# A change to a kernel

A Trainium2 kernel in Tile. Each change is traced through the code before it is run; then its result is given, and at the end why.

## The inputs

From the reference program:

~~~python
D_MODEL = 1024
BATCH = 1
SEQ = 1024
DEPTH = 2
N_MIXERS = 2
GDN_HEADS = 8
GDN_HEAD_DIM = 128
GDN_DIM = GDN_HEADS * GDN_HEAD_DIM
GDN_CONV = 4
GDN_CHUNK = 64
S5_DIM = D_MODEL
S5_GROUP = 16
S5_GROUPS = S5_DIM // S5_GROUP
S5_STATE = 64
S5_CHUNK = 128
XA_HEADS = 4
XA_HEAD_DIM = 128
XA_DIM = XA_HEADS * XA_HEAD_DIM
MEM_LEN = 256
D_FF = 4 * D_MODEL
MIX_DIM = GDN_DIM + XA_DIM
GDN_IN = 4 * GDN_DIM + 2 * GDN_HEADS + XA_DIM
S5_IN = S5_DIM + XA_DIM
DN_ALPHA = (2 * DEPTH) ** 0.25
DN_BETA = (8 * DEPTH) ** -0.25
LN_EPS = 1e-5
RMS_EPS = 1e-6
N_GDN_LAYERS = (DEPTH + N_MIXERS - 1) // N_MIXERS
N_S5_LAYERS = DEPTH // N_MIXERS
kernel_name = "hybrid_gdn_s5_memxattn_deepnorm"
~~~

The reference program's inputs, by name, type and shape:

~~~text
x: float32 [1, 1024, 1024]
mem: float32 [1, 256, 1024]
w_kv_mem: float32 [2, 1024, 1024]
w_o: float32 [2, 1536, 1024]
ln1_g: float32 [2, 1024]
ln1_b: float32 [2, 1024]
ln2_g: float32 [2, 1024]
ln2_b: float32 [2, 1024]
mlp_w1: float32 [2, 1024, 4096]
mlp_w2: float32 [2, 4096, 1024]
gdn_w_in: float32 [1, 1024, 4624]
gdn_conv_w: float32 [1, 4, 3072]
gdn_a_log: float32 [1, 8]
gdn_dt_bias: float32 [1, 8]
gdn_norm_g: float32 [1, 128]
s5_w_in: float32 [1, 1024, 1536]
s5_a_re: float32 [1, 64, 64]
s5_a_im: float32 [1, 64, 64]
s5_b_re: float32 [1, 64, 64, 16]
s5_b_im: float32 [1, 64, 64, 16]
s5_c_re: float32 [1, 64, 16, 64]
s5_c_im: float32 [1, 64, 16, 64]
s5_log_dt: float32 [1, 64]
s5_d: float32 [1, 1024]
s5_w_glu: float32 [1, 1024, 1024]
s5_b_glu: float32 [1, 1024]
~~~

## The kernel

This version passes the check below. Parts that the changes do not touch are left out, as marked.

~~~python
import math
from contextlib import ExitStack
import numpy as np
import concourse.bass as bass
import concourse.tile as tile
from concourse import mybir
from concourse.masks import make_identity
F32 = mybir.dt.float32
F32R = mybir.dt.float32r
AF = mybir.ActivationFunctionType
ALU = mybir.AluOpType
AX = mybir.AxisListType
P = 128
T = 1024
D = 1024
KT = D // P
HALF = 512
# ... lines 18 to 20 left out
def f32(ap):
    return ap.bitcast(F32)
class Trunk:
# ... lines 24 to 33 left out
        self.ps = ctx.enter_context(tc.tile_pool(name="ps", bufs=1, space=bass.MemoryType.PSUM))
# ... lines 35 to 46 left out
    def settle(self, first, last, reach=0.0, ahead=15.0, passes=1, margin=0.0, late=0.0, hold=1e3, stay=(0.0, 0.0), turn_=0.0):
        E = mybir.EngineType
# ... lines 49 to 53 left out
        before = set().union(*[uses(i) for i in traced[:k0]])
# ... lines 55 to 92 left out
        for x, i in enumerate(ins):
            new, big, shared = [], 1, i.engine in (E.DVE, E.Pool)
# ... lines 95 to 138 left out
        after, then = [[] for _ in ins], [[] for _ in ins]
# ... lines 140 to 144 left out
        held, next_ = {}, [[] for _ in ins]
# ... lines 146 to 156 left out
        sets = [{AF.Exp: 0, AF.Tanh: 0, AF.Sin: 1, AF.Gelu_apprx_tanh: 2, AF.Sigmoid: 3}.get(i.func) if i.opcode == "Activation" else None for i in ins]
# ... lines 158 to 161 left out
        for _ in range(passes):
# ... lines 163 to 178 left out
            for t in turn:
                held = sum(1 for nm in users if self.home[nm][:2] == t and nm in before)
# ... lines 181 to 183 left out
            def room(x):
# ... lines 185 to 193 left out
            ready, wait = [0.0] * n, [len(d | f) for d, f in zip(deps, follow)]
# ... lines 195 to 269 left out
    def price(self, i, big):
        E = mybir.EngineType
# ... lines 272 to 283 left out
        if i.engine == E.PE:
# ... lines 285 to 289 left out
            part = i.outs[0].bass_ap.ap[0][1] / P
# ... lines 291 to 296 left out
        if i.engine == E.Activation:
            bank = self.home.get(i.ins[0].bass_ap.tensor.name, "s")[0] == "ps"
# ... lines 299 to 315 left out
    def tile(self, tag, shape, dt=F32, nm="t"):
        self.uid += 1
        t = self.sp.tile(shape, dt, tag=tag, name=f"{nm}_{self.uid}", bufs=self.TAGS[tag])
        self.home[t.tensor.name] = "sp", tag, self.TAGS[tag]
        return t
    def psum(self, tag="mm", nm="ps", shape=(P, HALF)):
        self.uid += 1
        t = self.ps.tile(list(shape), F32, tag=tag, name=f"{nm}_{self.uid}", bufs=self.BANKS[tag])
        self.home[t.tensor.name] = "ps", tag, self.BANKS[tag]
        return t
    def load_raw(self, src, nm="raw"):
        r = self.tile("raw", [P, 1024], F32, nm)
        self.nc.sync.dma_start(r, src)
        return r
    def load_split(self, src, tag, nm):
        nc = self.nc
        r = self.load_raw(src, nm + "r")
        hi = self.tile(tag, [P, 1024], F32R, nm + "h")
        lo = self.tile(tag, [P, 1024], F32R, nm + "l")
        nc.scalar.copy(hi, r)
        nc.vector.tensor_tensor(lo, r, f32(hi), op=ALU.subtract)
        return hi, lo
    def load_split2(self, src, tag, nm):
        nc = self.nc
        r = self.load_raw(src, nm + "r")
        out = []
        for c in range(2):
            hi = self.tile(tag, [P, HALF], F32R, nm + "h")
            lo = self.tile(tag, [P, HALF], F32R, nm + "l")
            s = r[:, c * HALF:(c + 1) * HALF]
            nc.scalar.copy(hi, s)
            nc.vector.tensor_tensor(lo, s, f32(hi), op=ALU.subtract)
            out.append((hi, lo))
        return out
    def mm3(self, ps, a, b, start, stop, onto=False):
        mm = self.nc.tensor.matmul
        mm(ps, a[0], b[0], start=start, stop=False, skip_group_check=onto)
        mm(ps, a[0], b[1], start=False, stop=False, skip_group_check=onto)
        mm(ps, a[1], b[0], start=False, stop=stop, skip_group_check=onto)
    def new_xT(self):
        return [self.new_half(h) for h in range(2)]
    def new_half(self, h):
        return tuple(self.tile("xT", [P, KT, HALF], F32R, f"xT{p}{h}") for p in "hl")
    def proj_half(self, w, xT, h, nm, banks=("mm",)):
        self.proj += 1
        ps = self.psum(banks[self.proj % len(banks)], nm)
        for k in range(KT):
            t, c = (w[k // 4], k % 4) if isinstance(w, list) else (w, k)
            c = slice(c * P, (c + 1) * P)
            self.mm3(ps, (t[0][:, c], t[1][:, c]), (xT[h][0][:, k, :], xT[h][1][:, k, :]), k == 0, k == KT - 1)
        return ps
    def proj_fm(self, src, xT, evac, nm, banks=("mm",)):
# ... lines 368 to 412 left out
        t = self.tile("xT", [P, 4, 1024], dt, nm)
# ... lines 414 to 465 left out
        ps = self.psum("pa", "xt", (P, 4, P))
# ... lines 467 to 472 left out
        for hi, lo in outs:
# ... lines 474 to 479 left out
        hi, lo = xT[tau // 4]
# ... lines 481 to 489 left out
            t = [self.tile("w1", [P, 2, HALF], F32R, "xB") for _ in range(4)]
            return [t[0:2], t[2:4]]
        t = self.tile("xT", [P, 2, 4, HALF], F32R, "xB")
# ... lines 493 to 503 left out
        hi = self.tile(tag, [P, HALF], F32R, nm + "h")
        lo = self.tile(tag, [P, HALF], F32R, nm + "l")
        nc.scalar.copy(hi, s)
        nc.vector.tensor_tensor(lo, s, f32(hi), op=ALU.subtract)
# ... lines 508 to 510 left out
        o = self.tile("h4", [P, HALF], F32, "hid") if self.home[x.tensor.name][0] == "ps" else x
# ... lines 512 to 523 left out
            A11 = self.tile("h4", [P, HALF], F32, "hid")
# ... lines 525 to 533 left out
        p1 = self.tile("h3", [P, HALF], F32, "p1")
# ... lines 535 to 548 left out
    def mlp_weights(self, i, n, more):
# ... lines 550 to 560 left out
        A21, A22 = (self.tile("h4", [P, HALF], F32, "w1r") for _ in range(2))
        for c, o in enumerate((A21, A22)):
            self.nc.sync.dma_start(o, self.a["w1"][i, 2 * n + 1][:, c * HALF:(c + 1) * HALF])
        new = lambda nm: self.tile("h3", [P, HALF], F32, nm)
# ... lines 565 to 572 left out
        O = {}
# ... lines 574 to 581 left out
    def mlp_pair(self, n, O, B, ahead, held):
        nc = self.nc
        V = nc.vector
        new = lambda nm: self.tile("h3", [P, HALF], F32, nm)
        X = {1: "11", 2: "21", 3: "22", 4: "n4", 5: "t1", 6: "t2", 7: "t3"}
        go = lambda m, ps, start: self.block(ps, O[m], B[X[m]], start)
# ... lines 588 to 656 left out
    def mlp_first(self, i, B, ahead, side):
        held = []
        self.layer = i
        O = self.mlp_weights(i, 0, not ahead)
        for n in range(16):
            nxt = self.mlp_weights(i, n + 1, n + 1 >= 4) if n < 15 else None
            self.mlp_pair(n, O, B, ahead, held)
            O = nxt
# ... lines 665 to 668 left out
        self.sets = [("mm", "mm", "pi", "po"), ("pa", "pa", "pa", "sc")]
# ... lines 670 to 678 left out
    def mlp_round(self, i, r, pairs, xd, acc, side):
# ... lines 680 to 684 left out
        r1, r2, t2 = self.quad(F32, "wr"), [], []
        for j, n in enumerate(pairs):
            if j == 4:
                r1.append(self.tile("raw", [P, 1024], F32, "wr"))
            w2(n, 0, r1[j])
        def source(m, j, n):
# ... lines 691 to 693 left out
                r2.append(self.tile("w1" if j < 4 else "raw", [P, 1024], F32, "wr"))
                w2(n, 1, r2[j])
            if m == 6:
                sub(r1[j][:, L], r1[j][:, R], r1[j][:, L])
                t2.append(acc["t2"][:, j] if j < 4 else self.tile("h4", [P, HALF], F32, "t2"))
# ... lines 699 to 706 left out
        left = {1: 0, 2: 1, 3: 6, 4: 2, 5: 3, 6: 4, 7: 5}
        into = {1: 0, 6: 1, 2: 0, 7: 3, 5: 3, 4: 2, 3: 1}
        held, fresh = {}, {0, 1, 2, 3}
        if "t2" not in acc:
            acc["t2"] = self.tile("xT", [P, 4, HALF], F32, "t2")
        for at, m in enumerate((1, 2, 6, 5, 7, 3, 4)):
            own, onto = at % 2, m in (6, 7, 4, 3)
            if not onto:
                held[own] = [self.psum(t, f"q{m}") for t in self.sets[own]]
            bank = held[own]
            for j, n in enumerate(pairs):
                s = self.tile("h3", [P, HALF], F32, "hr")
# ... lines 719 to 731 left out
                    x = self.tile("h4", [P, HALF], F32, "xr")
# ... lines 733 to 738 left out
    def operand(self, s, nm):
        nc = self.nc
        hi = self.tile("h2", [P, HALF], F32R, nm + "h")
        lo = self.tile("h1", [P, HALF], F32R, nm + "l")
        nc.scalar.copy(hi, s)
        nc.vector.tensor_tensor(lo, s, f32(hi), op=ALU.subtract)
        return hi, lo
# ... lines 746 to 750 left out
            r = self.tile("raw", [P, 1024], F32, "hr")
# ... lines 752 to 756 left out
                    both = self.tile("w1", [P, 2, HALF], F32R, "hk")
                    hi, lo = both[:, 0], both[:, 1]
                else:
                    hi, lo = (self.tile(("h3", "h4")[x], [P, HALF], F32R, "hk") for x in range(2))
# ... lines 761 to 785 left out
        early = self.tile("h1", [P, 3 * P], F32, "early")
# ... lines 787 to 798 left out
        self.bd = self.tile("h4", [P, 8, 64], F32, "bd")
        self.iv = self.tile("h4", [P, HALF], F32, "iv")
        self.zi = self.tile("h4", [P, 8, 64], F32, "zi")
# ... lines 802 to 814 left out
    def load_xT(self, wba, wt, part):
        nc = self.nc
        rows = self.x_rows
        raw = [t[:, n, :] for t in rows for n in range(4)]
        wr = self.tile("raw", [P, 1024], F32, "wir")
# ... lines 820 to 825 left out
        first = {0: slice(0, 256), 1: slice(256, 512), 3: slice(512, 1024)}
# ... lines 827 to 838 left out
        xT = self.new_xT()
        w0 = [self.tile("w1", [P, 1024], F32R, "wi" + "hl"[n]) for n in range(2)]
# ... lines 841 to 873 left out
    def gdn_load_x(self):
        nc = self.nc
        wba = self.tile("h1", [P, KT * 16], F32, "wba")
        wt = self.tile("h1", [P, KT, 2, 16], F32R, "wbah")
        ba = self.tile("h1", [P, 8, 16], F32, "ba")
        pt = self.psum("pa", "bat", (P, 8, 32))
        pss = [self.psum(("po", "sc")[h], "ba") for h in range(2)]
        def part(h, xT, k):
            ps = pss[h]
            nc.tensor.matmul(ps[:32, :], wt[:, k].rearrange("p s c -> p (s c)"), xT[h][0][:, k, :], start=k == 0, stop=False)
            nc.tensor.matmul(ps[:16, :], wt[:, k, 0, :], xT[h][1][:, k, :], start=False, stop=k == KT - 1)
        xT, w0 = self.load_xT(wba, wt, part)
# ... lines 886 to 890 left out
            bt = self.tile("h1", [P, HALF], F32, "baT")
# ... lines 892 to 902 left out
    def gates(self, ba):
        nc = self.nc
        G = lambda n: self.small.pop().rearrange("p (t h) -> p t h", t=8)
# ... lines 906 to 917 left out
        tmp = self.tile("h1", [P, 4, 8, 8], F32, "tmp")
# ... lines 919 to 946 left out
        gs = self.tile("h1", [P, P], F32, "gcT")
        gr = self.tile("h1", [P, 2, 8, 4], F32, "gcr")
# ... lines 949 to 963 left out
    def conv_silu(self, m, xT, outs, tag, w=None):
# ... lines 965 to 967 left out
        def evac(h, ps):
            b = h * HALF
            nc.scalar.copy(cv[:, 3 + b:3 + b + HALF], ps)
            o = outs[h]
            w = self.cw[:, m, :]
            nc.scalar.activation(o, ps, AF.Copy, scale=w[:, 3:4])
            for j in range(3):
                nc.vector.scalar_tensor_tensor(o, cv[:, b + j:b + j + HALF], w[:, j:j + 1], o, op0=ALU.mult, op1=ALU.add)
            th = self.tile(tag, [P, HALF], F32, "th")
            nc.scalar.activation(th, o, AF.Tanh, scale=0.5)
            nc.vector.scalar_tensor_tensor(o, th, 1.0, o, op0=ALU.add, op1=ALU.mult)
# ... lines 979 to 991 left out
    def gdn_keys(self, h, xT, w=None):
# ... lines 993 to 1013 left out
        kd = self.tile("h1", [P, 4, P], F32, "kd")
# ... lines 1015 to 1021 left out
        n = self.tile("h1", [P, 4, P], F32, "NT")
# ... lines 1023 to 1037 left out
    def gdn_inverse_(self, h0):
        nc = self.nc
        V, G = nc.vector, nc.gpsimd
        X = self.tile("h5", [P, HALF], F32, "X1")
        Y = self.tile("h5", [P, HALF], F32, "X2")
# ... lines 1043 to 1064 left out
        T21 = Y[:, 64:128].rearrange("p (i c) -> p i c", i=8)
        V.tensor_tensor(wv, bc(T8[:, 1], 2), bc(Z, 1), op=ALU.mult)
        V.tensor_reduce(T21, wv, axis=AX.X, op=ALU.add)
# ... lines 1068 to 1109 left out
    def gdn_invert_tiles(self, h):
# ... lines 1111 to 1114 left out
        bank = lambda: self.psum("pi", "iv", (P, 8, 64))
        mm = lambda *a: nc.tensor.matmul(*a, start=True, stop=True)
        flat = lambda x: x.rearrange("p t c -> p (t c)")
        copy = (nc.scalar.copy, V.tensor_copy)
        nm = self.tile("h4", [P, HALF], F32, "nm")
# ... lines 1120 to 1123 left out
        for hf in range(2):
# ... lines 1125 to 1132 left out
        ps = bank()
# ... lines 1134 to 1142 left out
        ps, pt = bank(), self.psum("pa", "iv", (P, 8, 64))
# ... lines 1144 to 1148 left out
        TT = self.TT[h] = [self.tile("h3", [P, 4, P], F32, "iv") for _ in range(2)]
        V.tensor_copy(v0, ps[:, 0:4])
        for hf in range(2):
# ... lines 1152 to 1155 left out
        ps, pt = bank(), self.psum("pa", "iv", (P, 8, 64))
# ... lines 1157 to 1159 left out
        x = self.tile("h4", [P, 8, 64], F32, "x2")
# ... lines 1161 to 1163 left out
        ps = bank()
        for t in range(8):
            mm(ps[q[t % 2], t // 2], x[q[1], t], TT[t // 4][q[1], t % 4, q[1]])
        for hf in range(2):
# ... lines 1168 to 1182 left out
        d = self.tile("h2", [P, 4, P], F32, "Dq")
# ... lines 1184 to 1203 left out
    def gdn_gate(self, h, xT):
        nc = self.nc
        self.zs[h] = []
        def evac(hf, ps):
            th = self.tile("h2", [P, HALF], F32, "thz")
            nc.scalar.activation(th, ps, AF.Tanh, scale=0.5)
            zc = self.tile("h2", [P, HALF], F32, "zc")
            nc.scalar.copy(zc, ps)
            nc.vector.scalar_tensor_tensor(th, th, 1.0, zc, op0=ALU.add, op1=ALU.mult)
            self.zs[h].append(th)
        return self.proj_steps(self.a["w_in"][24 + h], xT, evac, "wz")
    def gdn_projections(self, h, xT):
# ... lines 1216 to 1221 left out
        self.qT[h] = [self.tile("h2", [P, HALF], F32, "qT") for _ in range(2)]
        self.qe[h] = []
        queries = self.conv_silu(h, xT, self.qT[h], "h2")
        for hf in range(2):
# ... lines 1226 to 1231 left out
        self.vT[h] = [self.tile("h2", [P, HALF], F32, "vT") for _ in range(2)]
        values = self.conv_silu(16 + h, xT, self.vT[h], "h2")
        gate = self.gdn_gate(h, xT)
        for hf in range(2):
# ... lines 1236 to 1242 left out
        for hf in range(2 * more):
# ... lines 1244 to 1246 left out
    def gdn_fill(self, h, xT, wait=0.0):
# ... lines 1248 to 1261 left out
    def gdn_recur(self, h):
# ... lines 1263 to 1267 left out
            kd = [self.tile("h3", [P, 4, P], F32, "kdl") for _ in range(2)]
# ... lines 1269 to 1271 left out
        for hf in range(2):
            nc.sync.dma_start(kd[hf], self.kdd[h, hf])
        S = None
        for hf in range(2):
            po = self.psum("po", "po", (P, 4, P))
            for t in range(4):
# ... lines 1278 to 1281 left out
                else:
# ... lines 1283 to 1286 left out
                    nc.tensor.matmul(po[:, t, :], qe[hf][:, t * P:(t + 1) * P], S, start=True, stop=False)
                    yield
                pe = self.psum("sc", "pe", (P, P))
# ... lines 1290 to 1292 left out
                yield
                if tt < 7:
                    pS = self.psum("sc", "pS", (P, P))
# ... lines 1296 to 1301 left out
                nc.tensor.matmul(po[:, t, :], at[:, tt, :], e, start=S is None, stop=True)
# ... lines 1303 to 1305 left out
                if t < 3:
                    yield
            so = self.sso[:, 4 * hf:4 * hf + 4, h]
            on = self.tile("h3", [P, 4, P], F32, "on")
            nc.scalar.copy(on, po)
# ... lines 1311 to 1317 left out
            yield
    def gdn_out_last(self):
        nc = self.nc
        while self.outs:
            h, hf, on = self.outs.pop()
            pt = self.psum("pi", "ot", (P, 4, P))
            for t in range(4):
                nc.tensor.transpose(pt[:, t, :], on[:, t, :], self.ident)
            oT = self.tile("h3", [P, 8, 64], F32, "oT")
            nc.vector.scalar_tensor_tensor(oT.rearrange("p s n -> p n s"), pt.rearrange("p t (n s) -> p (t n) s", s=8), self.ng,
                                           self.zs[h][hf].rearrange("p (n s) -> p n s", s=8), op0=ALU.mult, op1=ALU.mult)
            nc.sync.dma_start(self.cat[h * P:(h + 1) * P].rearrange("d (s n) -> d s n", s=8)[:, :, 64 * hf:64 * hf + 64], oT)
    def mem_kv(self, i, kv, front):
        nc = self.nc
        mh, ml = [], []
        for c in range(2):
            r = self.load_raw(self.a["memT"][:, c * 1024:(c + 1) * 1024], "mem")
            for q in range(2):
# ... lines 1336 to 1339 left out
                else:
                    hi = self.tile("h5" if front else "h2", [P, 2, 256], F32R, "memh")
                    lo = self.tile("h5" if front else "h2", [P, 2, 256], F32R, "meml")
                nc.scalar.copy(hi.rearrange("p k m -> p (k m)"), s)
                nc.vector.tensor_tensor(lo.rearrange("p k m -> p (k m)"), s, f32(hi.rearrange("p k m -> p (k m)")), op=ALU.subtract)
                mh.append(hi)
                ml.append(lo)
        q4 = self.quad(F32R, "kv")
        kh, kl = (x.rearrange("p (h m) -> p h m", h=4) for x in q4[0:2])
        vh, vl = (x.rearrange("p (m d) -> p m d", m=2) for x in q4[2:4])
        kv.extend((kh, kl, vh, vl))
        for h in range(4):
            two = not front and h % 2 == 0
            w = self.load_split2(self.a["wk"][i, h], "h3", "wk") if two else [self.load_split(self.a["wk"][i, h], "w1", "wk")]
            ps = self.psum("mm", "mk")
            for k in range(KT):
                v, c = (w[k // 4], k % 4) if two else (w[0], k)
                c = slice(c * P, (c + 1) * P)
                self.mm3(ps[:, :256], (v[0][:, c], v[1][:, c]), (mh[k // 2][:, k % 2, :], ml[k // 2][:, k % 2, :]), k == 0, k == KT - 1)
            nc.scalar.copy(kh[:, h, :], ps[:, :256])
            nc.vector.tensor_tensor(kl[:, h, :], ps[:, :256], f32(kh[:, h, :]), op=ALU.subtract)
            yield
        pv = [self.psum(b, "mv") for b in (("pi", "sc") if front else ("po", "sc"))]
        for c in range(4):
            w = self.load_split(self.a["wv"][i, c], "w1", "wv")
            for m in range(2):
                for j in range(2):
                    k = 2 * c + j
                    s, t = slice(j * HALF, (j + 1) * HALF), slice(m * P, (m + 1) * P)
                    self.mm3(pv[m], (mh[c][:, j, t], ml[c][:, j, t]), (w[0][:, s], w[1][:, s]), k == 0, k == KT - 1)
            if c == 3:
                for m in range(2):
                    nc.scalar.copy(vh[:, m, :], pv[m])
                    nc.vector.tensor_tensor(vl[:, m, :], pv[m], f32(vh[:, m, :]), op=ALU.subtract)
            yield
    def attend_q(self, src, xT, tags):
        nc = self.nc
        w = self.load_split(src, "w1", "wq")
        for hf in range(2):
            ps = self.proj_half(w, xT, hf, "wq")
# ... lines 1380 to 1386 left out
            nc.vector.tensor_tensor(lo, ps, f32(hi), op=ALU.subtract)
            yield hi, lo
    def attend_s(self, q, kv, h, tags, banks):
        nc = self.nc
        kh, kl = kv[:2]
        scale = P ** -0.5
        pp = []
        for c in range(2):
            ps = self.psum(banks[c], "sc", (P, 2, 256))
            for j in range(2):
                t = slice((2 * c + j) * P, (2 * c + j + 1) * P)
                self.mm3(ps[:, j, :], (q[0][:, t], q[1][:, t]), (kh[:, h, :], kl[:, h, :]), True, True)
            mx = self.tile("st", [P, 6], F32, "mx")
            nc.vector.tensor_reduce(mx[:, 0:2], ps, axis=AX.X, op=ALU.max)
            nc.vector.tensor_scalar(mx[:, 0:2], mx[:, 0:2], -scale, None, op0=ALU.mult)
            p = self.tile(tags[2], [P, 2, 256], F32, "p")
            for j in range(2):
                nc.scalar.activation(p[:, j, :], ps[:, j, :], AF.Exp, bias=mx[:, j:j + 1], scale=scale, accum_out=mx[:, 2 + j:3 + j])
            nc.vector.reciprocal(mx[:, 4:6], mx[:, 2:4])
            for j in range(2):
# ... lines 1407 to 1417 stand in the diff
            lo = self.tile(tags[4], [P, HALF], F32R, "pTl")
            nc.scalar.copy(hi, ps)
            nc.vector.tensor_tensor(lo, ps, f32(hi), op=ALU.subtract)
            pt.append((hi, lo))
        return pt
    def attend_v(self, pt, kv, h, hf, permute):
        vh, vl = kv[2:]
        ps = self.psum("mm", "pv")
        d = slice(h * P, (h + 1) * P)
        for m in range(2):
            self.mm3(ps, (vh[:, m, d], vl[:, m, d]), pt[m], m == 0, m == 1)
        self.keep_rows(8 + h, hf, ps, permute)
    def keep_rows(self, k, hf, ps, permute):
        nc = self.nc
        o = self.tile("h3", [P, 8, 64], F32, "ct")
        rows = self.cat[k * P:(k + 1) * P]
        if permute:
            nc.scalar.copy(o.rearrange("p s n -> p n s"), ps.rearrange("p (n s) -> p n s", s=8))
            nc.sync.dma_start(rows.rearrange("d (s n) -> d s n", s=8)[:, :, 64 * hf:64 * hf + 64], o)
        else:
            of = o.rearrange("p s n -> p (s n)")
            nc.scalar.copy(of, ps)
            nc.sync.dma_start(rows[:, hf * HALF:(hf + 1) * HALF], of)
    def out_proj(self, i, y, done, early):
        nc = self.nc
        tags = iter(["h2"] * 9 + ["h3"] * 7 + ["h4"] * 2)
        wk, hk = [], [[], [], []]
        def part(src, hi, lo, tag):
            r = self.tile(tag, [P, HALF], F32, "or")
            nc.sync.dma_start(r, src)
            nc.scalar.copy(hi, r)
            nc.vector.tensor_tensor(lo, r, f32(hi), op=ALU.subtract)
        def weights(j):
            wk.append([])
            for c in range(2):
                wk[j].append([self.tile(next(tags), [P, HALF], F32R, "ow") for _ in range(2)])
                part(self.a["w_o"][i, 5 + j][:, c * HALF:(c + 1) * HALF], *wk[j][c], "h3")
        def row(j, h, hi, lo, tag):
            hk[j].append((hi, lo))
            part(self.cat[(5 + j) * P:(6 + j) * P, h * HALF:(h + 1) * HALF], hi, lo, tag)
        for took in self.out_seven(i, y, early):
            if took == "early":
                ch = self.tile("xT", [P, 6, HALF], F32R, "oc")
                weights(0)
                for j in range(2):
                    row(j, 0, ch[:, 2 * j], ch[:, 2 * j + 1], "h3")
            elif took == "late":
                weights(1)
                weights(2)
                row(2, 0, ch[:, 4], ch[:, 5], "h3")
            else:
                yield took
        for j in range(3):
            row(j, 1, *[self.tile(next(tags), [P, HALF], F32R, "oc") for _ in range(2)], "raw")
        for tau in range(8):
            yield from self.acc_steps(tau, hk, wk, self.adder(y[tau]), ("pi", "po", "sc"))
            done(tau)
    def out_seven(self, i, y, early):
        nc = self.nc
        V = nc.vector
        tt = lambda o, x, z, op: V.tensor_tensor(o, x, z, op=op)
        A_, S_ = ALU.add, ALU.subtract
        pairs = (8, 9), (10, 11), (0, 1), (2, 3)
        sets = [("mm", "mm", "pa", "pa")] * 2 if early else [("mm", "mm", "pi", "po"), ("pa", "pa", "pa", "sc")]
        w = self.a["w_o"][i]
        row = lambda k: self.cat[k * P:(k + 1) * P]
        L, R = slice(0, HALF), slice(HALF, 2 * HALF)
# ... lines 1485 to 1487 left out
                o.append(self.tile("xT", [P, 8, HALF], F32, "os"))
# ... lines 1489 to 1493 left out
        def sources(m, j):
            if j == 4:
                out = []
                for src, c in ((row(4), m in (4, 8)), (w[4], m in (3, 8))):
                    out.append(self.tile("h3", [P, HALF], F32, "o4"))
                    nc.sync.dma_start(out[-1], src[:, (L, R)[c]])
                return out
            aL, bL, aR, bR, rL, qL, rR, qR = (x[h][:, 4 * p + j] for x in (ab, rq) for h in range(2) for p in range(2))
            if m == 6:
                if j % 2 == 0:
                    spare.append([self.tile("w1", [P, 2, HALF], F32, "os") for _ in range(2)])
                s1, t2 = (x[:, j % 2] for x in spare[j // 2])
                tt(s1, aR, bR, A_)
                tt(rL, rR, rL, S_)
                tt(aR, aL, aR, S_)
                tt(t2, qR, rL, S_)
                tt(aL, s1, aL, S_)
            elif spare:
                s1, t2 = (x[:, j % 2] for x in spare[j // 2])
            if m == 7:
                tt(rR, qR, rR, S_)
                tt(bL, bL, aL, S_)
            if m == 4:
                tt(t2, qL, t2, S_)
            return {1: lambda: (aL, rL), 2: lambda: (bL, qL), 6: lambda: (aL, t2), 5: lambda: (s1, rL), 7: lambda: (aR, rR),
                    3: lambda: (bL, qR), 4: lambda: (bR, t2)}[m]()
        def operand(s, tag, nm):
            if isinstance(tag, str):
                t = self.tile(tag, [P, 2, HALF], F32R, nm)
                hi, lo = t[:, 0], t[:, 1]
            else:
                hi, lo = (self.tile(t, [P, HALF], F32R, nm) for t in tag)
            nc.scalar.copy(hi, s)
            tt(lo, s, f32(hi), S_)
            return hi, lo
        chain = {1: 0, 6: 0, 7: 0, 4: 0, 2: 1, 5: 1, 3: 1, 8: 0, 0: 1}
        into = {1: 0, 6: 1, 2: 0, 7: 3, 5: 3, 4: 2, 3: 1, 8: 3, 0: 0}
        held, fresh = {}, {0, 1, 2, 3}
        for m in (2, 1, 6, 7, 4, 5, 3, 8, 0):
            onto = m in (6, 7, 4, 3)
            if not onto:
                held[chain[m]] = [self.psum(t, f"o{m}") for t in sets[chain[m]]]
            bank = held[chain[m]]
            items = {0: (4,), 8: (4,), 3: range(5), 4: range(5)}.get(m, range(4))
            for j in items:
                left, right = sources(m, j)
# ... lines 1540 to 1564 left out
        self.yd = d("yd", [8, 8, P, P])
# ... lines 1566 to 1585 left out
    def s5_compact(self):
        nc = self.nc
        V, G = nc.vector, nc.gpsimd
        a = self.a
        sg = self.const("sg", [P, 1])
        G.memset(sg, 1.0)
        G.memset(sg[0:64], -1.0)
        self.sg = sg
# ... lines 1594 to 1599 left out
        tt = lambda o, x, y, op: V.tensor_tensor(o, x, y, op=op)
        M, A_, S_ = ALU.mult, ALU.add, ALU.subtract
# ... lines 1602 to 1637 left out
    def s5_phases(self):
# ... lines 1639 to 1641 left out
        M, A_, S_ = ALU.mult, ALU.add, ALU.subtract
# ... lines 1643 to 1650 left out
        room = self.tile("h5", [P, HALF], F32, "ph")
# ... lines 1652 to 1688 left out
    def combine(self, x, y, pr, pi, b, nm, tag="h5"):
# ... lines 1690 to 1692 left out
        gs = slice(4 * b, 4 * b + 4)
        xb, yb = (z[:, gs, :].unsqueeze(2).to_broadcast([P, 4, n, 16]) for z in (x, y))
        pr, pi = (z.rearrange("p d g -> p g d").unsqueeze(3).to_broadcast([P, 4, n, 16]) for z in (pr, pi))
        eng.tensor_tensor(o, xb, pr, op=ALU.mult)
        eng.tensor_tensor(w, yb, pi, op=ALU.mult)
        eng.tensor_tensor(o, o, w, op=ALU.add)
        return o
    def s5_coeffs(self, m):
        nc = self.nc
        V = nc.vector
        M, A_, S_ = ALU.mult, ALU.add, ALU.subtract
        tt = lambda o, x, y, op: V.tensor_tensor(o, x, y, op=op)
# ... lines 1705 to 1716 left out
        tt(co[:, 0], co[:, 0], x[:, 2], A_)
        tt(co[:, 1], x[:, 1], fr, M)
        tt(x[:, 2], x[:, 0], fi, M)
        tt(co[:, 1], co[:, 1], x[:, 2], S_)
        yield co
    def s5_mats(self, m, co, banks):
# ... lines 1723 to 1725 left out
        gl = [slice(4 * b, 4 * b + 4) for b in range(2)]
        h1 = []
        for b in range(2):
            h1.append(self.combine(co[:, 2], co[:, 3], re[:, 0:8, gl[b]], im[:, 0:8, gl[b]], b, "H1"))
            nc.gpsimd.dma_start(self.h1d[m, :, gl[b], 0:8], h1[b])
        dd = [self.dd(2 * m + b) for b in range(2)]
        pz = self.psum(banks[0], "pz", (P, 2, P))
        both = co.rearrange("p f g i -> p (f g i)")
        for b in range(2):
            for g in range(4):
                c = 16 * (4 * b + g)
                nc.tensor.matmul(pz[32 * g:32 * g + 32, b], both[:, c:c + 32], flat(h1[b][:, g]), start=True, stop=True)
# ... lines 1738 to 1743 left out
        for b in range(2):
# ... lines 1745 to 1747 left out
            pg = self.psum(banks[2 * b + 1], "pg", (P, 4, P))
# ... lines 1749 to 1753 left out
    def s5_u(self, m, xT):
        nc = self.nc
        u = self.s5t[:, T:2 * T] if m == 1 else self.s5t[:, 0:T]
        def evac(hf, ps):
            nc.scalar.copy(u.rearrange("p (s n) -> p s n", s=8)[:, 4 - 4 * hf:8 - 4 * hf], ps.rearrange("p (s n) -> p s n", s=4)[:, ::-1, :])
        w = self.load_split(self.a["w_in5"][m], "w1", "wu")
        evac(0, self.proj_half(w, xT, 0, "wu"))
        yield
        evac(1, self.proj_half(w, xT, 1, "wu"))
        nc.sync.dma_start(self.ud[m].rearrange("s c n -> c s n"), u.rearrange("p (s n) -> p s n", s=8))
        yield
# ... lines 1765 to 1768 left out
    def s5_driving(self, m):
        out = []
        for b in range(2):
            gs = slice(4 * b, 4 * b + 4)
            G1 = self.s5_load("G1", "h1", self.g1d[m, :, gs])
            c, q = (2 * m + b) % 8, m // 4
            tabs = []
            for x in range(2):
                t = self.tile("h2", [P, 4, P], F32, "tab")
# ... lines 1778 to 1782 left out
    def s5_reading(self, m):
        M0 = self.last_local if m == 7 else self.s5_local(m, self.s5t[:, T:2 * T])
        H = [self.s5_load("H1", "h2" if m == 7 else "h1", self.h1d[m, :, 4 * b:4 * b + 4, 1:9, :].rearrange("p g d o -> p g (d o)")) for b in range(2)]
# ... lines 1786 to 1791 left out
    def s5_drive(self, m, loads):
        nc = self.nc
        V = nc.vector
        M, A_ = ALU.mult, ALU.add
# ... lines 1796 to 1798 left out
        for b, (G1, tab) in enumerate(loads):
            g0 = 8 * m + 4 * b
            def swap(o, x):
                nc.scalar.copy(o[0:64], x[64:128])
                nc.scalar.copy(o[64:128], x[0:64])
            p1 = self.psum("pa", "p1", (P, 4, P))
            for g in range(4):
                nc.tensor.matmul(p1[:, g, :], G1[:, g], u[:, 4 * b + g, :], start=True, stop=True)
            r = self.tile("h1", [P, 4, P], F32, "r")
            t1 = self.tile("h3", [P, 4, P], F32, "t1")
            t2 = self.tile("h3", [P, 4, P], F32, "t2")
            swap(r, p1)
            V.tensor_tensor(t1, p1, tab[0], op=M)
            V.tensor_tensor(t2, r, tab[1], op=M)
            V.tensor_tensor(t1, t1, t2, op=A_)
            for g in range(4):
                V.tensor_tensor_scan(t2[:, g, :], self.r8[:, g0 + g:g0 + g + 1].to_broadcast([P, P]), t1[:, g, :], 0.0, M, A_)
            V.tensor_tensor(t1, t2, tab[1], op=M)
            V.tensor_tensor(r, t2, tab[0], op=M)
            swap(t2, t1)
            V.tensor_tensor(r, r, t2, op=A_)
            rs.append(r)
        return u, rs
    def s5_read(self, m, u, rs, M0, H):
        nc = self.nc
        for b, r in enumerate(rs):
            H1 = H[b]
            py = self.psum(("po", "pa")[b], "py", (P, 4, P))
            for g in range(4):
                nc.tensor.matmul(py[:, g, :], M0[:, 4 * b + g, :], u[:, 4 * b + g, :], start=True, stop=False)
                nc.tensor.matmul(py[:, g, 1:], H1[:, g], r[:, g, 0:P - 1], start=False, stop=True)
            zg = self.tile("h3", [P, 4, P], F32, "zg")
            nc.scalar.activation(zg, py, AF.Gelu_apprx_tanh)
            nc.sync.dma_start(self.yd[m].rearrange("s (o g) n -> (s o) g n", o=16)[:, 4 * b:4 * b + 4, :], zg)
    def dd(self, n):
        o = self.tile("S", [P, 16], F32, "dd")
        self.nc.vector.tensor_scalar(o, self.quads, self.dsk[:, n:n + 1], None, op0=ALU.mult)
# ... lines 1836 to 1885 stand in the diff
        def queries(h, hf):
            if hf == 0:
                q[h] = self.attend_q(self.a["w_in"][32 + h], xT, tags), []
            q[h][1].append(next(q[h][0]))
        def scores(h, hf):
            return self.attend_s(q[h][1][hf], kv, h, tags, banks[hf])
        queries(0, 0)
        queries(0, 1)
        p = [scores(0, 0)]
        for h in range(4):
# ... lines 1896 to 1901 left out
            ta = self.attend_t(p[0], tags)
# ... lines 1903 to 1906 left out
            tb = self.attend_t(p[1], tags)
            self.attend_v(ta, kv, h, 0, True)
            if h < 3:
                p = [scores(h + 1, 0)]
            else:
                self.take(last, 3.3)
# ... lines 1913 to 1919 stand in the diff
        banks = ("pi", "sc")
        kv = []
        mem = self.mem_kv(1, kv, True)
        def K(n):
            for _ in range(n):
                next(mem)
        def U(m, hf):
            if hf == 0:
                self.us[m % 2] = self.s5_u(m, xT)
            next(self.us[m % 2])
        def Q(h, hf):
            if hf == 0:
# ... lines 1932 to 1940 stand in the diff
            if m == 0:
                loads[0] = self.s5_driving(0)
            r[m] = self.s5_drive(m, loads.pop(m))
            if m < 7:
                loads[m + 1] = self.s5_driving(m + 1)
            r[m] += self.s5_reading(m)
        def read(m):
            self.s5_read(m, *r.pop(m))
        g = self.glu()
        G = lambda: next(g, None)
        self.last_local = self.s5_local(7, self.tile("scr", [P, 10 * P], F32, "ml")[:, :8 * P])
        todo = {"K": lambda: K(1), "D": drive, "R": read, "Q": Q, "S": S, "T": T, "V": V, "U": U, "G": G}
        for step in self.FRONT.split():
            todo[step[0]](*[int(c) for c in step[1:]])
    def run(self):
        nc = self.nc
        a = self.a
        d = lambda n, shape: self.dp.tile(shape, F32, tag=n, name=n)
        self.dsk = self.const("dsk", [P, 16])
        self.quads = self.const("quads", [P, 16])
        self.busy_start()
        self.gdn_consts()
        self.s5_scratch()
        self.wsum = d("wsum", [2, 4, 2, P, T])
        self.cat = d("cat0", [1536, T])
        xT, w0 = self.gdn_load_x()
        self.kTs = self.quad(F32, "kT")
        self.TT, self.qT, self.qe, self.vT, self.zs, self.outs = {}, {}, {}, {}, {}, []
        for h in range(2):
            for _ in self.gdn_keys(h, xT, (w0, None)[h]):
                pass
# ... lines 1972 to 1974 left out
        kv = []
        for _ in self.mem_kv(0, kv, False):
            pass
        tags = ("h4", "h3", "h2", "h2", "h2")
        fill = self.gdn_fill(0, xT, 30.0)
        self.memory_heads(xT, kv, tags, fill)
# ... lines 1981 to 1990 left out
        y = self.rows(x)
# ... lines 1992 to 1999 left out
        for _ in steps:
            pass
        self.cat = d("cat1", [1536, T])
        def u_front(xT):
            self.s5t = self.tile("xT", [P, 4 * T], F32, "s5t")
            self.us = [self.s5_u(m, xT) for m in range(2)]
            for u in self.us:
                next(u)
                yield
        xT = self.mlp_block(0, B, ahead, self.x1, self.s5_side, self.x2, u_front)
# ... lines 2010 to 2012 left out
        y = self.rows(self.x2)
        steps, B, ahead = self.block_end(1, y, self.x3)
        for _ in steps:
            pass
        self.mlp_block(1, B, ahead, self.x3, None, a["out"].rearrange("(n s) d -> s n d", s=8), None)
        self.settle(self.begin, self.nc.cur_bb.bb.instructions[-1], reach=40.0, ahead=1e9, margin=0.2, late=0.7, stay=(0.7, 4.0), turn_=0.04)
    def busy_start(self):
        nc = self.nc
        self.x_rows = [self.tile("xT", [P, 4, 1024], F32, "x") for _ in range(2)]
        ones = [self.x_rows[0][:, 1, :P], self.tile("h2", [P, P], F32, "ws")]
        for o in ones:
            nc.vector.memset(o, 1.0)
        ps = self.psum("mm", "ws", (P, P))
# ... lines 2026 to 2028 left out
    def rows(self, src):
        tags = iter(["h1"] * 7 + ["h5"] * 5 + ["h4"] * 4)
        y = [[self.tile(next(tags), [P, HALF], F32, "y") for c in range(2)] for tau in range(8)]
        for tau in range(8):
            for c in range(2):
                self.nc.sync.dma_start(y[tau][c], src[tau][:, c * HALF:(c + 1) * HALF])
        return y
    def block_end(self, i, y, xd):
        V = self.nc.vector
        B, ahead = {}, []
        def done(tau):
            if tau == 0:
                self.gb1 = self.load_gb(self.a["ln1_g"][i:i + 1], self.a["ln1_b"][i:i + 1])
            if tau in (0, 4):
                for m in (("11", "21"), ("22", "t1", "t2", "t3"))[tau // 4]:
# ... lines 2044 to 2051 left out
            pa, pc = (self.flipped(x) for x in y[tau])
            if tau < 4:
                for m, x, o in (("11", pa, y[tau][0]), ("21", pc, y[tau][1])):
# ... lines 2055 to 2060 left out
            t1, t2 = (as4(w[:, n * HALF:(n + 1) * HALF]) for n in range(2))
            V.tensor_tensor(t1, pa, a, op=ALU.subtract)
            fill("t1", t1)
            V.tensor_tensor(t2, pc, t1, op=ALU.subtract)
            fill("t2", t2)
            fill("22", pc)
            V.tensor_tensor(a, t2, a, op=ALU.subtract)
            fill("t3", a)
            V.tensor_tensor(c, c, t2, op=ALU.subtract)
            if tau == 7:
                self.mlp_ahead(i, 3, B, ahead)
                B["n4"] = self.x_parts("w1")
# ... lines 2073 to 2075 left out
    def mlp_block(self, i, B, ahead, xd, side, out, more):
        new = []
        def done(y, tau):
            if tau == 0:
                self.gb2 = self.load_gb(self.a["ln2_g"][i:i + 1], self.a["ln2_b"][i:i + 1])
                if more:
                    new.extend(self.new_xT())
# ... lines 2083 to 2091 left out
            if more and tau == 7:
                self.last_x(y, new, more(new))
            elif more and tau < 6:
                self.transpose_x(y[tau], tau, new)
        self.mlp_first(i, B, ahead, side)
        self.mlp_second(i, xd, done, side)
        return new
    def s5_side(self, fb, banks=None):
# ... lines 2100 to 2104 left out
        elif fb <= 4:
# ... lines 2106 to 2110 left out
        if 5 <= fb <= 12:
            co = next(self.coeffs.pop(fb - 5))
            self.s5_mats(fb - 5, co, banks)
def tiles(w):
    n = w.shape[1] // 128
    return np.ascontiguousarray(w.reshape(8, 128, n, 128).transpose(2, 1, 0, 3).reshape(n, 128, 1024))
def layouts(x):
# ... lines 2118 to 2121 left out
    o["memT"] = c(x["mem"][0].T.reshape(8, 128, 256).transpose(1, 0, 2).reshape(128, 2048))
    o["wk"] = np.stack([tiles(x["w_kv_mem"][i][:, :512]) for i in range(2)])
    o["wv"] = c(x["w_kv_mem"][:, :, 512:].reshape(2, 4, 2, 128, 512).transpose(0, 1, 3, 2, 4).reshape(2, 4, 128, 1024))
    for n in ("ln1_g", "ln1_b", "ln2_g", "ln2_b"):
        o[n] = c(x[n])
    o["w1"] = np.stack([tiles(x["mlp_w1"][i]) for i in range(2)])
    o["w2"] = c(x["mlp_w2"].reshape(2, 32, 128, 1024))
    w = x["gdn_w_in"][0]
    o["w_in"] = tiles(np.concatenate([w[:, :4096], w[:, 4112:]], 1))
    o["wba"] = c(w[:, 4096:4112].reshape(8, 128, 16).transpose(1, 0, 2).reshape(128, 128))
    o["cw"] = c(x["gdn_conv_w"][0].reshape(4, 24, 128).transpose(2, 1, 0))
    o["al"] = c(x["gdn_a_log"].reshape(1, 8))
    o["dtb"] = c(x["gdn_dt_bias"].reshape(1, 8))
    o["ng"] = c(x["gdn_norm_g"].reshape(128, 1))
    swap = np.arange(1024).reshape(8, 8, 16).transpose(0, 2, 1).reshape(1024)
    w = x["s5_w_in"][0]
    o["w_in5"] = tiles(np.concatenate([w[:, :1024][:, swap], w[:, 1024:]], 1))
# ... lines 2139 to 2141 left out
    o["ldt"] = c(x["s5_log_dt"].reshape(1, 64))
    halves = lambda a: c(np.concatenate([a[:, :32], a[:, 32:]], 0))
    o["aim_t"] = halves(aim)
    o["ldt_t"] = c(x["s5_log_dt"].reshape(2, 32))
    b = [x[f"s5_b_{r}"][0].transpose(1, 0, 2) for r in ("re", "im")]
    o["b1"], o["b2"] = c(np.concatenate(b, 0)), c(np.concatenate(b[::-1], 0))
    d = [x[f"s5_c_{r}"][0].transpose(2, 0, 1) for r in ("re", "im")]
    o["c1"], o["c2"] = c(np.concatenate(d, 0)), c(np.concatenate(d[::-1], 0))
# ... lines 2150 to 2156 stand in the diff
    return o
_OUT = [T, D]
def kernel(**inputs):
    import concourse.bacc as _bacc
    from concourse.bass_utils import run_bass_kernel_spmd as _run
    nc = _bacc.Bacc("TRN2", target_bir_lowering=False, num_devices=1)
# ... lines 2163 to 2171 left out
    return r.results[0]["out_0_dram"].reshape(1, T, D)
~~~

## The check

Each version is built for the chip and then run in the instruction-level simulator with its race detector on. The run must end, and the outputs must be finite and agree with the reference within bounds. A version can fail by a data race, a semaphore race, a deadlock, NaN or inf, wrong values, a read of memory that it has not written, or a refusal by the build. The simulator fills memory that was never written with NaN and refuses most reads of bytes that still belong to an earlier tile. Tile gives a tile its slot at its first write; tiles of one tag take their slots in the order in which the code first writes them, while other ready work may be reordered; a deadlock over slots is found when the kernel is built.

## Change 1, to the kernel above

~~~diff
--- before.py
+++ after.py
@@ -1407,11 +1407,11 @@
                 nc.vector.tensor_scalar(p[:, j, :], p[:, j, :], mx[:, 4 + j:5 + j], None, op0=ALU.mult)
             pp.append(p)
         return pp
-    def attend_t(self, pp, tags):
+    def attend_t(self, pp, tags, banks=("po", "sc")):
         nc = self.nc
         pt = []
         for m in range(2):
-            ps = self.psum(("po", "sc")[m], "pT")
+            ps = self.psum(banks[m], "pT")
             for t in range(4):
                 nc.tensor.transpose(ps[:, t * P:(t + 1) * P], pp[t // 2][:, t % 2, m * P:(m + 1) * P], self.ident)
             hi = self.tile(tags[3], [P, HALF], F32R, "pTh")
@@ -1836,50 +1836,108 @@
         return o
     def glu(self):
         nc = self.nc
+        tt = nc.vector.tensor_tensor
+        A_, S_ = ALU.add, ALU.subtract
         bg = self.const("bglu", [P, 8])
         nc.sync.dma_start(bg, self.a["bglu"])
-        ws = [self.load_split(self.a["w_glu"][m], "w1", "wg") for m in range(2)]
-        zT = self.new_xT()
-        def rows(h, ks):
-            for k in ks:
-                r = self.tile("h2", [P, 4, P], F32, "zg")
-                nc.sync.dma_start(r, self.yd[k].rearrange("s c n -> c s n")[:, 4 * h:4 * h + 4])
-                r = r.rearrange("p s n -> p (s n)")
-                nc.scalar.copy(zT[h][0][:, k, :], r)
-                nc.vector.tensor_tensor(zT[h][1][:, k, :], r, f32(zT[h][0][:, k, :]), op=ALU.subtract)
-        for h in range(2):
-            rows(h, range(KT - 2))
-        for k in range(KT - 2, KT):
+        w, z, room = [], [], []
+        def load(t, rows, get):
+            for k in rows:
+                get(t[:, k], k)
+        def weights(c):
+            return lambda o, k: nc.sync.dma_start(o, self.a["w_glu"][k][:, c * HALF:(c + 1) * HALF])
+        def gated(h):
+            return lambda o, k: nc.sync.dma_start(o.rearrange("p (s n) -> p s n", s=4), self.yd[k].rearrange("s c n -> c s n")[:, 4 * h:4 * h + 4])
+        new = lambda nm: self.tile("xT", [P, KT, HALF], F32, nm)
+        w.append(new("gw"))
+        z.append(new("gz"))
+        for k in range(4):
+            load(w[0], (k,), weights(1))
+            load(z[0], (k,), gated(0))
+        yield
+        w.append(new("gw"))
+        z.append(new("gz"))
+        for k in range(4):
+            load(w[1], (k, 4 + k), weights(0))
+            load(z[1], (k,), gated(1))
+        for k in (4, 5, 6, 7):
             for h in range(2):
-                rows(h, (k,))
-        yield
-        def evac(m, hf, ps):
-            sg = self.tile("h3", [P, HALF], F32, "sig")
-            nc.scalar.activation(sg, ps, AF.Sigmoid, bias=bg[:, m:m + 1])
-            z = self.tile("h4", [P, HALF], F32, "zz")
-            nc.vector.tensor_tensor(z, f32(zT[hf][0][:, m, :]), f32(zT[hf][1][:, m, :]), op=ALU.add)
-            nc.vector.tensor_tensor(sg, sg, z, op=ALU.mult)
-            nc.sync.dma_start(self.cat[m * P:(m + 1) * P, hf * HALF:(hf + 1) * HALF], sg)
-        def part(w, ps, hf, ks):
-            for k in ks:
-                c = slice(k * P, (k + 1) * P)
-                self.mm3(ps, (w[0][:, c], w[1][:, c]), (zT[hf][0][:, k, :], zT[hf][1][:, k, :]), k == 0, k == KT - 1)
-        first = [(m, hf) for hf in range(2) for m in range(2)]
-        pss = []
-        for n, (m, hf) in enumerate(first):
-            pss.append(self.psum(("pa", "pa", "pa", "pi")[n], "wg"))
-            part(ws[m], pss[-1], hf, range(KT - 2))
-            if n < 2:
+                load(z[h], (k,), gated(h))
+            load(w[0], (k,), weights(1))
+            if k > 4:
                 yield
-        for (m, hf), ps in sorted(zip(first, pss), key=lambda x: x[0]):
-            part(ws[m], ps, hf, range(KT - 2, KT))
-            evac(m, hf, ps)
-        yield
-        for m in range(2, 8):
-            w = (self.load_split2(self.a["w_glu"][m], "h2", "wg") if m == 2 else self.load_split(self.a["w_glu"][m], "w1", "wg"))
-            for h in range(2):
-                evac(m, h, self.proj_half(w, zT, h, "wg"))
-            yield
+        def sources(m, j):
+            aL, aR, bL, bR = (w[c][:, 4 * p + j] for p in range(2) for c in range(2))
+            rL, rR, qL, qR = (z[c][:, 4 * p + j] for p in range(2) for c in range(2))
+            if m == 5:
+                if j % 2 == 0:
+                    room.append([self.tile("w1", [P, 2, HALF], F32, "gs") for _ in range(2)])
+                s, t2 = (x[:, j % 2] for x in room[j // 2])
+                tt(s, aR, bR, op=A_)
+                tt(rL, rR, rL, op=S_)
+            elif room:
+                s, t2 = (x[:, j % 2] for x in room[j // 2])
+            if m == 6:
+                tt(t2, qR, rL, op=S_)
+                tt(aR, aL, aR, op=S_)
+                tt(aL, s, aL, op=S_)
+            if m == 3:
+                tt(s, bL, aL, op=S_)
+            if m == 7:
+                tt(rL, qR, rR, op=S_)
+            if m == 4:
+                tt(t2, qL, t2, op=S_)
+            return {1: lambda: (aL, rL), 5: lambda: (s, rL), 6: lambda: (aL, t2), 3: lambda: (s, qR),
+                    7: lambda: (aR, rL), 4: lambda: (bR, t2), 2: lambda: (bL, qL)}[m]()
+        def operand(s, tag, nm):
+            if isinstance(tag, str):
+                t = self.tile(tag, [P, 2, HALF], F32R, nm)
+                hi, lo = t[:, 0], t[:, 1]
+            else:
+                hi, lo = (self.tile(t, [P, HALF], F32R, nm) for t in tag)
+            nc.scalar.copy(hi, s)
+            tt(lo, s, f32(hi), op=S_)
+            return hi, lo
+        keep = {0: ["h2"] * 4, 1: ["h1"] * 3 + ["h4"], 3: ["h1"] * 4}
+        o = {}
+        def gate(q, t, x):
+            m, h = t + 4 * (q < 2), q % 2
+            if q == 2:
+                o[q, t] = self.tile("h3", [P, HALF], F32, "sig")
+                y = self.tile("h3", [P, HALF], F32, "zz")
+                gated(0)(y, t)
+            else:
+                y = z[h][:, m]
+            nc.scalar.activation(o[q, t], x, AF.Sigmoid, bias=bg[:, m:m + 1])
+            tt(o[q, t], o[q, t], y, op=ALU.mult)
+            nc.sync.dma_start(self.cat[m * P:(m + 1) * P, h * HALF:(h + 1) * HALF], o[q, t])
+        sets = ("pa", "pa", "pa", "sc"), ("mm", "mm", "pi", "po")
+        held = {}
+        for m in (1, 5, 6, 3, 7, 4, 2):
+            own, onto = int(m in (5, 3, 2)), m in (6, 7, 4, 3)
+            if not onto:
+                held[own] = [self.psum(t, f"g{m}") for t in sets[own]]
+            bank = held[own]
+            for j in range(4):
+                left, right = sources(m, j)
+                a = operand(left, "raw", "gk")
+                b = operand(right, ("h2", "h2"), "gx")
+                for t in range(4):
+                    c = slice(t * P, (t + 1) * P)
+                    self.mm3(bank[t], (a[0][:, c], a[1][:, c]), b, j == 0 and not onto, j == 3, onto)
+                    if j < 3:
+                        continue
+                    if m in (1, 5, 6):
+                        q = {1: 0, 5: 3, 6: 1}[m]
+                        o[q, t] = self.tile(keep[q][t], [P, HALF], F32, "go")
+                        nc.scalar.copy(o[q, t], bank[t])
+                    elif m == 4:
+                        gate(2, t, bank[t])
+                    else:
+                        q = {3: 1, 7: 3, 2: 0}[m]
+                        tt(o[q, t], bank[t], o[q, t], op=A_)
+                        gate(q, t, o[q, t])
+                yield
     def memory_heads(self, xT, kv, tags, last):
         q = {}
         banks = ("pi", "pa"), ("pa", "pa")
@@ -1913,7 +1971,7 @@
             self.attend_v(tb, kv, h, 1, True)
             if h < 3:
                 p.append(scores(h + 1, 1))
-    FRONT = "K K D0 K K U20 U21 R0 D1 K K U30 U31 R1 D2 K K Q00 U40 U41 R2 D3 Q01 S00 U50 U51 R3 D4 T00 V00 S01 Q10 U60 U61 R4 D5 Q11 T01 V01 S10 U70 U71 R5 D6 T10 V10 Q20 S11 Q30 R6 D7 Q21 Q31 T11 V11 S20 R7 S21 T20 G V20 G T21 V21 S30 S31 G T30 T31 V30 V31 G G G G G G G"
+    FRONT = "K K D0 K K U20 U21 R0 D1 K K U30 U31 R1 D2 K K Q00 U40 U41 R2 D3 Q01 S00 U50 U51 R3 D4 T00 V00 S01 Q10 U60 U61 R4 D5 Q11 T01 V01 S10 U70 U71 R5 D6 T10 V10 Q20 S11 Q30 R6 D7 Q21 G Q31 G T11 V11 S20 R7 G S21 G T20 V20 G T21 V21 S30 G S31 T30 G T31 V30 V31 G G G G G G G G G G G G G G G G G G G G G G G G"
     def s5_front(self, xT):
         tags = ("h4", "h4", "h5", "h4", "h5")
         q, p, t, r, loads = {}, {}, {}, {}, {}
@@ -1932,9 +1990,9 @@
                 q[h] = self.attend_q(self.a["w_in5"][8 + h], xT, ("gb",) if h == 3 else tags), []
             q[h][1].append(next(q[h][0]))
         def S(h, hf):
-            p[hf] = self.attend_s(q[h][1][hf], kv, h, tags, ("mm", "mm") if h == 3 and hf else banks)
+            p[hf] = self.attend_s(q[h][1][hf], kv, h, tags, ("pi", "mm") if h == 3 or h == 2 and hf else banks)
         def T(h, hf):
-            t[hf] = self.attend_t(p[hf], tags)
+            t[hf] = self.attend_t(p[hf], tags, ("po", "mm") if h > 1 else ("po", "sc"))
         def V(h, hf):
             self.attend_v(t[hf], kv, h, hf, False)
         def drive(m):
@@ -2150,7 +2208,7 @@
     o["dskT"] = np.zeros((4, 32, 16), np.float32)
     o["dskT"][:, :16] = x["s5_d"].reshape(16, 4, 16).transpose(1, 2, 0)
     o["dskT"] = o["dskT"].reshape(128, 16)
-    o["w_glu"] = tiles(x["s5_w_glu"][0][swap][:, swap])
+    o["w_glu"] = c(x["s5_w_glu"][0][swap][:, swap].reshape(8, 128, 1024))
     o["bglu"] = c(x["s5_b_glu"][0][swap].reshape(8, 128).T)
     w = x["w_o"]
     o["w_o"] = c(np.stack([w[0], np.concatenate([w[1][:1024][swap], w[1][1024:]])]).reshape(2, 12, 128, 1024))
~~~

### Trace

1. The diff, hunk by hunk.
 - `attend_t` gains a `banks` argument that names its two PSUM tags.
 - `glu` is rewritten as seven products. It uses four `xT` tiles [128, 8, 512] fp32, `w1` scratch, `raw` and `h2` operands, `h1`/`h2`/`h4` results, `h3` for the third quarter, and all eight PSUM banks.
 - `FRONT` has new placements and a new number of `G` steps.
 - `S` and `T` move to `pi`/`mm` and `po`/`mm` for late heads.
 - The host layout of `w_glu` becomes plain row blocks, still (8, 128, 1024).

2. `attend_t`. `self.psum(banks[m], "pT")` defaults to `("po", "sc")`, so `memory_heads` keeps its tags. `T` passes `("po", "mm")` for h > 1. Tile orders reuse of each bank, so this closes.

3. Weight layout. `w_glu[k][:, c * HALF:(c + 1) * HALF]` holds contraction rows 128k to 128k+127 and output columns of half c. This is the stationary form for `lhsT.T @ rhs`. `w[0]` receives `weights(1)`, the right columns, and `w[1]` receives `weights(0)`. Rows 0 to 3 of `w[0]` come in the first segment and rows 4 to 7 in the loop over k. `w[1]` gets `(k, 4 + k)` for k = 0..3. All eight rows of both are written. `z[0]` and `z[1]` likewise get 0..3 and then 4..7.

4. Is the algebra right? Name A11 = aL, A12 = bL, A21 = aR, A22 = bR, B11 = rL, B12 = rR, B21 = qL, B22 = qR.
 - m=1: A11·B11.
 - m=5: s = A21+A22 and rL = B12−B11.
 - m=6: t2 = B22−(B12−B11), aR = A11−A21, aL = s−A11. The order matters, and aR is computed before aL is overwritten.
 - m=3: s = A12−aL, times B22.
 - m=7: rL = B22−B12, times aR.
 - m=4: t2 = B21−t2, the negated factor, times A22.
 - m=2: A12·B21.
 These are the seven Winograd products with the sign of the fourth folded in.

5. Accumulation. Own set 0 carries P1, then P1+P6, then +P7, then −P4. Own set 1 carries P5, then P5+P3. Saved values are o[0]=P1, o[3]=P5, o[1]=P1+P6.
 - m=3 gives o[1] = P1+P6+P5+P3 = C12.
 - m=7 gives o[3] = P1+P6+P7+P5 = C22.
 - m=4 gives C21 directly from PSUM.
 - m=2 starts a new set and gives o[0] = P1+P2 = C11.
 `start` is `j == 0 and not onto`. The Trainium skill's PSUM page says a matmul without `first_mm` adds where bits are set, and the earlier products set them over the same full banks. The sums are right.

6. Output indices. q=0 and q=1 have m = t+4, the right columns held in `w[0]`; q=2 and q=3 have m = t. h = q % 2 matches the halves. The gating value for q=0 is `z[0][:, t+4]` = qL and for q=1 is qR; both are never overwritten. For q=3 it is rR, never overwritten. For q=2 it is rL, overwritten at m=5, and `gated(0)(y, t)` reloads it from `yd[t]`. That closes the stale value.

7. Room tiles. At m=5, j=0 and j=2 append two `w1` tiles each. j=1 and j=3 use the second halves. m=1 comes before any room exists, and its branch uses neither name, since the dict holds uncalled lambdas. Each `tt` has legal SBUF operands, or one PSUM and one SBUF operand.

8. `xT` slots. The first `G` follows `Q30`, the last reader of `xT[0]`, so its two tiles can replace the two tiles of half 0. The second `G` follows `Q31`, the last reader of `xT[1]`. The old code also took four tiles of this tag. No cycle appears.

9. `yd` reads. Segment 2 loads k=4 and k=5, after `R4` and `R5`. `R7` stands before the third `G`, which loads k=6; the fourth loads k=7. All are written before they are read in program order.

10. PSUM. m=1 takes three `pa` and one `sc` in segment 5, at the `G` after `V20`. Afterwards `T21`, `T30` and `T31` use `po`/`mm`, `S30` and `S31` use `pi`/`mm`, and `V` uses `mm`. None needs a held bank. m=5 takes `mm mm pi po` only after `V31`. No deadlock is seen.

11. Result slots. `h1` carries 3 + 4 = 7 results, and `rows` holds seven `h1` tiles at once in the passing code. `h2` holds 4 results plus operands, against nine held in `out_proj`. Both fit.

12. Does `FRONT` run the whole generator? Segments: one up to the first `yield`; three ending at k = 5, 6, 7; then 7 products × 4 trips = 28. In all, 32 calls are needed. For comparison, the old generator had 1 + 2 + 1 + 6 = 10 yields, and the old string has 3 + 7 = 10 `G` steps, an exact match.

13. The new string. `G` stands after `Q21`, `Q31`, `R7`, `S21`, `V20`, `S30` and `T30`: seven. After `V31` the run of `G` counts as 24. That gives 31 calls. The call order is 1 to 4 for loads, 5 to 8 for m=1, 9 to 12 for m=5, 13 to 16 for m=6, 17 to 20 for m=3, 21 to 24 for m=7, 25 to 28 for m=4, and 29 to 31 for m=2 with j = 0, 1, 2. Segment 32, m=2 with j=3, would not run.

14. What segment 32 does. At `j < 3: continue` the earlier trips skip the evacuation. Only j=3 performs `tt(o[0, t], bank[t], o[0, t])` and `gate(0, t, ...)`, which writes `cat` rows of blocks 4 to 7, columns 0 to 511. `g` is local to `s5_front`, and the printed lines draw from it only through `G`. `out_seven` reads `row(4)` and `out_proj` reads blocks 5, 6 and 7 with h=0 through `part(self.cat[...])`. `cat1` is a fresh DRAM tile, so these bytes have no writer.

15. Weighing. Algebra, indices, slots and banks close. What remains is one generator step too few by the count, which is certain on every schedule if the count of the long run holds. The forecast is a read of never-written `cat1` bytes in the output projection. The count over a long run of equal tokens is the uncertain point; with one more `G` everything would close.

Verdict before the run: it reads memory that it has not written, or goes out of bounds (chance of passing: 46 in 100).

### Result

The version produced NaN or inf.

~~~text
NonfiniteError: cat1_8620 has 65536 nan elements, 100%
~~~

## Trying a fix

Steps 12 to 14 found this: the 31 `G` calls end before segment 32, so `gate(0, t, ...)` never writes rows 512 to 1023, columns 0 to 511. The 65536 NaN elements, 100% of the `cat1_8620` access, are one unwritten [128, 512] block of `cat1`, as read by `row(4)[:, L]` or `part`.

~~~diff
--- before.py
+++ after.py
@@ -2011,4 +2011,6 @@
         for step in self.FRONT.split():
             todo[step[0]](*[int(c) for c in step[1:]])
+        for _ in g:
+            pass
     def run(self):
         nc = self.nc
~~~

Draining `g` after `FRONT` runs the last trip, m=2 with j=3, whatever the count of `G` tokens, so every block of `cat1` has a writer before the output projection. The four `h2` results now live until that trip, beside two `h2` operands per trip, within the nine that `out_proj` holds. No new PSUM tile is taken. A hidden wrong value or a race in the first-run tail remains the risk, a moderate one, since the seven products recount correctly. Chance of passing: 88 in 100.

The patched version passed the check.

The run confirms that tracing the last segment closes the fault, and that no slot deadlock or race hid behind it; the patched version was not run on a chip. The patch cures the fault: `for _ in g: pass` adds the missing stores and no order of its own. It gives up no part of the change. One more `G` at the end of `FRONT` would be another place to mend, not tested here.

## Why change 1 failed

The deciding rule is in the code: a generator runs only as far as `next` drives it, and what stands past the last call is never traced; here neither the build nor Tile noticed that it is absent. The stated NaN fill makes the gap visible. Before the change the 10 yields of `glu` matched the 10 `G` steps of `FRONT`. A chip would be harmed too: the four stores are not in the program, so the projection would read whatever the DRAM held (not run).

The trace in hindsight. The forecast was right about the fault, a read of never-written `cat1` bytes in the output projection; the class reported is NaN or inf, not the one in the verdict. Steps 12 to 14 decided it, and they hold: the 7 early and 24 trailing `G` steps stand on a recount, as does the old match of 10 with 10. The result settles the doubt in step 15 only so far that fewer than 32 calls are made, since one missing call and two would leave the same bytes unwritten; the figure of 31 rests on the count of the tokens. Step 11 rested on analogy with tags whose sizes are left out, and the slot finding in step 8 on code only partly printed; the patched version's pass supports both. The trace named no second fault, and none showed.

To carry over. When a generator is driven by a hand-written schedule, count its segments, any code after the last `yield` included, against the calls after every rewrite, and see whether a segment left out holds stores that a later stage reads.
